# A change to a kernel

A Trainium2 kernel in raw Bass. Each change is traced through the code before it is run; then its result is given, and at the end why.

## The inputs

From the reference program:

~~~python
D_MODEL = 1024
BATCH = 1
SEQ = 256
DEPTH = 2
NSA_HEADS = 8
NSA_GROUPS = 2
NSA_HPG = NSA_HEADS // NSA_GROUPS
NSA_DK = 64
NSA_DV = 64
CMP_BLOCK = 32
CMP_STRIDE = 16
SLC_BLOCK = 64
N_SELECT = 16
WINDOW = 512
MLA_HEADS = 8
MLA_NOPE = 64
MLA_ROPE = 32
MLA_V = 64
MLA_Q_RANK = 384
MLA_KV_RANK = 256
ROPE_THETA = 10000.0
D_FF = 2816
N_MOD = 9
Q_BLOCK = 128
NORM_EPS = 1e-6
IN_SPLITS = (
    NSA_HEADS * NSA_DK,
    NSA_GROUPS * NSA_DK,
    NSA_GROUPS * NSA_DV,
    NSA_GROUPS * NSA_DK,
    NSA_GROUPS * NSA_DV,
    NSA_GROUPS * NSA_DK,
    NSA_GROUPS * NSA_DV,
    3 * NSA_HEADS,
    MLA_Q_RANK,
    MLA_KV_RANK,
    MLA_ROPE,
    2 * D_MODEL,
)
IN_TOTAL = sum(IN_SPLITS)
N_MIXERS = 2
N_A_LAYERS = (DEPTH + 1) // 2
N_B_LAYERS = DEPTH // 2
RMS_EPS = 1e-6
LRU_WIDTH = D_MODEL
LRU_HEADS = 4
LRU_BLOCK = LRU_WIDTH // LRU_HEADS
CONV_WIDTH = 4
LRU_C = 8.0
RWKV_HEAD = 64
RWKV_HEADS = D_MODEL // RWKV_HEAD
DECAY_LORA = 64
AAA_LORA = 64
GATE_LORA = 128
def setup_inputs(seed=0):
    out = dict(first_inputs(seed))
    for name, value in second_inputs(seed + 1).items():
        if name != "x":
            out[name + "_2"] = value
    return out
def setup_inputs(seed=0):
    import zlib
    import numpy as np
    out = dict(_drawn_inputs(seed))
    spreads = {}
    factors = {'cmpk_pe': 3.374,
     'mla_q_norm': 8.0,
     'mla_kv_norm': 5.332,
     'a_conv_b_2': 2.81,
     'a_gate_b_2': 8.0,
     'b_w1_2': 8.0,
     'b_w2_2': 8.0,
     'b_a0_2': 2.907,
     'b_a1_2': 2.999,
     'b_a2_2': 3.08,
     'b_gn_b_2': 33.685,
     'a_b_in_2': 3.126,
     'b_gn_g_2': 2.667}
    for name, (base, spread) in spreads.items():
        noise = np.random.default_rng([zlib.crc32(name.encode()), seed]).standard_normal(out[name].shape)
        drawn = base * np.exp(spread * noise) if base else spread * noise
        out[name] = __import__('jax').numpy.asarray(drawn.astype(out[name].dtype))
    for name, factor in factors.items():
        out[name] = (out[name] * factor).astype(out[name].dtype)
    return out
~~~

## The kernel

This version passes the check below. Parts that the changes do not touch are left out, as marked.

~~~python
import numpy as np
import concourse.bass as bass
from concourse import mybir
from contextlib import ExitStack
F32 = mybir.dt.float32
F32R = mybir.dt.float32r
ALU = mybir.AluOpType
ACT = mybir.ActivationFunctionType
AX = mybir.AxisListType
P = 128
D = 1024
S = 256
KD = D // P
QT = S // P
# ... lines 15 to 23 left out
NCMP = S // CMP_STRIDE - CMP_BLOCK // CMP_STRIDE + 1
NOPE, ROPE = 64, 32
# ... lines 26 to 36 left out
RH, RN = 16, 64
CH = 64
NCH = S // CH
LEVELS = 6
# ... lines 41 to 53 left out
def constant_columns():
    t = np.arange(S)
    c = {}
    c["ident"] = np.eye(P)
# ... lines 58 to 61 left out
    fold[NOPE:] = np.tile(np.eye(ROPE), (2, 2))
    c["fold"] = fold
    inv = np.float32(10000.0) ** (-np.arange(half, dtype=np.float32) / np.float32(half))
    ang = np.arange(S, dtype=np.float32)[None, :] * inv[:, None].astype(np.float32)
# ... lines 66 to 80 left out
    a, b = np.arange(CH)[:, None], np.arange(CH)[None, :]
    two = lambda m: np.concatenate([m, m], 0).reshape(P, -1)
    c["before"], c["upto"], c["eye"] = two(a < b), two(a <= b), two(a == b)
    c["levels"] = two(np.stack([(a >> n + 1 == b >> n + 1) & (a >> n & 1 == 0) & (b >> n & 1 == 1)
                                for n in range(LEVELS)], 1))
    c["within"] = np.tile((t % CH != 0).astype(float), (P, 1))
    c["head_of"] = np.kron(np.eye(2), np.ones((RN, 1)))
    return {k: v.astype(np.float32) for k, v in c.items()}
def packed(parts):
    at, n = {}, 0
    for k, w in parts:
        at[k] = (n, n + w)
        n += w
    return at, n
CONSTS = constant_columns()
ATTN = [k for k in CONSTS if k == "turn" or k.startswith(("causal", "alibi", "cmp"))]
DELTA = ["before", "upto", "eye", "levels", "within"]
# ... lines 98 to 111 left out
    def __init__(self, both):
        self.both = both
    def __getitem__(self, i):
        return self.both[:, i]
    def __iter__(self):
        return iter((self.both[:, 0], self.both[:, 1]))
FILLED = ("square_sums", "rstd", "head_sums", "head_spread", "chunk_used")
SHARED = {"root_part": "root", **{n: "bank_filled" for n in FILLED},
# ... lines 120 to 126 stand in the diff
        self.counts, self.events, self.sems = {}, {}, {}
        self.fixed = False
        self.taken = 0
    def sem(self, name):
        if name not in self.sems:
            self.sems[name] = self.ctx.enter_context(self.nc.semaphore(name))
        return self.sems[name]
    def did(self, name, key, also=(), by=1):
        kind = "bank_filled" if name.endswith("_raw") else SHARED.get(name, name)
        self.counts[kind] = self.counts.get(kind, 0) + by
        for event in ((name, key), *also):
            assert event not in self.events, event
            self.events[event] = (kind, self.counts[kind], self.taken)
        return self.sem(kind), by
    def of(self, name, key):
        if self.seen is None:
            return self.sem("first_writing"), 1
        sem, count, taken = self.seen[(name, key)]
        if (name, key) in self.events:
            taken = self.events[(name, key)][2]
        if not self.fixed:
            self.taken = max(self.taken, taken)
        return self.sem(sem), count
def program(nc, dram, out, seen, stream):
    ctx = ExitStack()
    with ctx:
        led = Ledger(nc, ctx, seen)
        did, of = led.did, led.of
        order = []
        kinds, split_no = [], {}
        def ahead(taken):
            free, taken = taken % 1 > 0, int(taken)
            last, n, cut = None, taken if free else max(taken - 1, 0), 0
            while n < len(kinds):
                if n >= taken and (cut == AHEAD + free or last is not None and n - last >= RING):
                    break
                if last is None:
                    last = n
# ... lines 165 to 189 left out
        stat = sb("stat", [P, 4, QT * RH])
# ... lines 191 to 224 left out
        key_tok = take(QT * 2 * ROPE).rearrange("p (t c) -> p t c", t=QT)
# ... lines 226 to 229 left out
        bank = ctx.enter_context(nc.psum_tensor("banks", [P, 8, 512], F32))
# ... lines 231 to 260 left out
        def by_head(i, n=1):
            return slots(i, n * KD * S).rearrange("p (q h m t) -> p q h m t", q=QT, h=RH, m=n)
        ar = slots(1, 2 * KD * S).rearrange("p (m k t) -> p m k t", m=2, k=KD)
        bt, kt_, v_t, g_t, bonus = slot[3:8]
        spare = nc.alloc_sbuf_tensor_at("spare", [P, KD * S], F32, offset=free_at)
        by_units = lambda x: x.rearrange("p (q h t) -> p q h t", q=QT, h=RH)
        xn_flat = xn[:, :, :].rearrange("p k t -> p (k t)")
        lab = by_units(xn_flat)
        b_rb, a_qv, pu = by_head(8, 2), by_head(10, 2), by_head(3, 2)
        k_tm, v_tm = by_head(12)[:, :, :, 0, :], by_head(13)[:, :, :, 0, :]
        lak, lrk = by_units(spare[:, :]), by_head(5)[:, :, :, 0, :]
        xit, xi, mi = by_head(1)[:, :, :, 0, :], by_head(3)[:, :, :, 0, :], by_head(4)[:, :, :, 0, :]
        yi = by_units(spare[:, :])
# ... lines 274 to 276 left out
        eh = [slice(0, CH), slice(CH, 2 * CH)]
# ... lines 278 to 282 left out
        xs_t = {j: (slot[3], slot[4])[at] for j, at in XS_AT.items()}
# ... lines 284 to 286 left out
        wide = {n: slots(i, QT * RH * RN) for n, i in (("kk", 5), ("bonus", 11), ("mean", 4), ("var", 5))}
        rkr_t, exp_plus = xn, slot[10]
# ... lines 289 to 291 left out
        def sum_tile(n, what, f):
            if what == SUM_A:
                return (sq if isinstance(n, int) else t_sq)[:, f, :]
            at = min(f, 1) + (f - 1) % 3 * (f > 0)
            if n == 6:
                return latent_n[:, at, :]
            return slot[10][:, (4 if what == SUM_C else 0) + at, :]
# ... lines 299 to 324 left out
        def cols(b, w=S, at=0):
            return bank[:, b, at:at + w]
        ident, ones, eps = const("ident"), const("ones"), const("eps")
# ... lines 328 to 352 left out
        GATE_PARTS = [(0, 2), (KD, KD + 2), (2, KD), (KD + 2, 2 * KD)]
# ... lines 354 to 377 left out
        def _(pe):
            led.taken, led.fixed = 0, True
            readers = {}
            def refill(*banks):
                for b in banks:
                    for event in readers.pop(b, ()):
                        pe.wait_ge(*of(*event))
# ... lines 385 to 394 left out
            def mm3(o, w, j, x, first, last):
                (wh, wl), (xh, xl) = w, x
                ks = slice(j * P, (j + 1) * P)
                mm(o, wl[:, ks], xh, first, False)
                mm(o, wh[:, ks], xl, False, False)
                return mm(o, wh[:, ks], xh, False, last)
            def mm_wide(b, w, j, x, k, first, last):
                (wh, wl), ks = w, slice(j * P, (j + 1) * P)
                mm(bank[:, b, :].rearrange("p (h t) -> p h t", h=2), wh[:, ks], x.both[:, :, k, :], first, False)
                return mm(cols(b), wl[:, ks], x.both[:, 0, k, :], False, last)
# ... lines 405 to 408 left out
            def mm(o, w, r, first, last):
                return nc.tensor.matmul(o, w, r, start=first, stop=last)
            def hold(b, n):
                refill(b)
                for _ in range(n):
                    mm(cols(b, P), ident, ident, True, True)
# ... lines 415 to 428 left out
            def squares_sum(n, k, kn, tts=range(QT)):
# ... lines 430 to 432 left out
                src = sq if isinstance(n, int) else t_sq
# ... lines 434 to 581 left out
            def mix(l, s, norm, next_norm):
# ... lines 583 to 608 left out
                at = 0
# ... lines 610 to 645 left out
                for t in range(QT):
                    pe.wait_ge(*of("key_tok", (l, t)))
# ... lines 648 to 748 left out
                def unit_transpose(u):
# ... lines 750 to 753 left out
                    for j in range(HPG):
                        for k in range(-(-w // P)):
                            n = min(P, w - k * P)
                            c = (j % 2) * S + k * P
                            mn = nc.tensor.transpose(bank[0:n, 4 + j // 2, c:c + P],
                                                     scores_of(u)[:, j, k * P:k * P + n], ident)
                    mn.then_inc(*did("prob_t_raw", (l, u)))
                    readers[4] = readers[5] = [("prob_t", (l, u))]
                def values(i):
                    q, us = PV[i]
                    refill(value_bank(i, 0), value_bank(i, 1))
# ... lines 765 to 790 left out
                def merge(m):
                    b = merge_bank(m)
                    refill(b)
# ... lines 794 to 821 left out
                for c in range(4):
                    for name, x, first in (("w_a", oa_hl, 0), ("w_b", ob_hl, 2)):
                        w, *used = cut(name, l * 4 + c)
                        if c == 0:
                            for i in range(first, first + 2):
# ... lines 827 to 882 left out
            def mem_values(i):
                for e in range(2):
                    bs = [2 * e, 2 * e + 1]
                    refill(*bs)
# ... lines 887 to 898 left out
            def cross(i):
# ... lines 900 to 904 left out
                for q in range(QT):
                    refill(4 + 2 * q, 5 + 2 * q)
# ... lines 907 to 915 left out
                for q in range(QT):
                    refill(4 + 2 * q, 5 + 2 * q)
                    pe.wait_ge(*of("mem_probs", (i, q)))
                    for h in range(MH):
                        for k in range(QT):
                            c = (h % 2) * S + k * P
                            mn = nc.tensor.transpose(bank[:, 4 + 2 * q + h // 2, c:c + P],
                                                     sc2[:, q, h, k * P:(k + 1) * P], ident)
# ... lines 924 to 928 left out
                for q in range(QT):
                    refill(2 * q, 2 * q + 1)
# ... lines 931 to 951 left out
            def head_sums(name, src, ready):
                refill(6)
                for k in range(KD):
                    pe.wait_ge(*of(ready, k))
                    for t in range(QT):
                        mn = mm(bank[:, 6, t * RH + 2 * k:t * RH + 2 * k + 2],
                                src[:, k, t * P:(t + 1) * P], const("head_of"), True, True)
                mn.then_inc(*did("head_sums", name))
                readers[6] = [("head_sums_read", name)]
            def head_spread(name, wait=0, at=0):
# ... lines 962 to 964 left out
                for k in range(KD):
                    b = at + k // 2
                    if k % 2 == 0:
                        refill(b)
                    for t in range(QT):
                        c = t * RH + 2 * k
                        mn = mm(cols(b, P, (k % 2) * S + t * P), wide[name][:, c * RN:(c + 2) * RN], ident,
# ... lines 972 to 975 left out
            def delta_mixer(i):
# ... lines 977 to 1005 left out
                head_sums("kk", kk_sq, "kk_sq")
                lora_up(5, P)
                pe.wait_ge(*of("xs_lower", (0, KD - 1)))
                for f, (name, n, done, readers_of) in enumerate(items(0)):
                    project(name, n, xs_hl[0], done, readers_of)
                    if f == 4:
                        head_spread("kk", at=4)
# ... lines 1013 to 1024 left out
            def delta_core():
                for k in range(KD):
                    pe.wait_ge(*of("rkv", (2, k)))
                for m, src in enumerate((v_t, ar[:, 0], bt, kt_)):
                    for q in range(QT):
                        b = 2 * (q % 2)
                        refill(b, b + 1)
                        for k in range(KD):
                            mn = nc.tensor.transpose(bank[:, b + k // 4, k % 4 * P:(k % 4 + 1) * P],
                                                     src[:, k, q * P:(q + 1) * P], ident)
                        mn.then_inc(*did("tm_raw", (m, q)))
                        readers[b] = readers[b + 1] = [("tm", (m, q))]
                    if m == 0:
                        head_spread("bonus", at=4)
                        pe.wait_ge(*of("ar", 0))
                        pe.wait_ge(*of("k_scaled", KD - 1))
                for n in range(4):
                    q, b = n // 2, 4 * (1 - n % 2)
                    refill(*range(b, b + 4))
                    for j in range(4):
                        k = 4 * (n % 2) + j
                        for m, src in enumerate((bt, kt_)):
                            for e in range(2):
# ... lines 1048 to 1055 stand in the diff
                def in_pairs(b, lhs, rhs, q, done, w=CH):
                    n = 512 // w
                    half = RH // 2
                    for first in range(2):
                        for j in range(half):
                            for e in range(2):
                                h = j + half * (first ^ e)
# ... lines 1063 to 1097 stand in the diff
                    pe.wait_ge(*of("inv_t", (LEVELS - 1, q)))
                    pe.wait_ge(*of("lakv", q))
                    pe.wait_ge(*of("tm", (1, q)))
                    in_pairs(b, xit, lambda e, q, h: a_qv[e, q, h, :, :], q, ("pu_raw", q), P)
                    readers[b] = readers[b + 1] = [("pu_front", q)]
                    readers[b + 2] = readers[b + 3] = [("pu_back", q)]
                def unit(c):
                    return eh[c % 2], c // 2
# ... lines 1106 to 1110 left out
                def gain(cs, bs):
                    refill(*bs)
                    for k in range(KD):
                        for p in range(2):
                            h = 2 * k + p
                            for m in range(2):
                                for c, b in zip(cs, bs):
# ... lines 1118 to 1120 left out
                                    mn = mm(bank[eh[p], b, k * CH:(k + 1) * CH], x, y, m == 0, m == 1)
# ... lines 1122 to 1125 left out
                refill(2, 3, 4, 5)
                for k in range(KD):
                    for p in range(2):
                        h = 2 * k + p
                        for c in (1, 2):
                            e, q = unit(c)
                            mn = mm(bank[eh[p], 2 * c + k // 4, k % 4 * P:(k % 4 + 1) * P], pu[e, q, h, 0, :],
# ... lines 1133 to 1137 left out
                refill(7)
                e, q = unit(3)
                for k in range(KD):
                    for p in range(2):
                        h = 2 * k + p
                        mn = mm(bank[eh[p], 7, k * CH:(k + 1) * CH], pu[e, q, h, 0, :], b_rb[e, q, h, 1, :],
# ... lines 1144 to 1146 left out
                def own(cs, bs):
                    refill(*bs)
                    for k in range(KD):
                        for p in range(2):
                            h = 2 * k + p
                            for m in range(2):
                                for c, b in zip(cs, bs):
# ... lines 1154 to 1156 left out
                                    mn = mm(bank[eh[p], b, k * CH:(k + 1) * CH], x, y, m == 0, m == 1)
# ... lines 1158 to 1160 left out
                def through(c, lhs, rhs, b, done):
                    for first in range(2):
                        for j in range(KD // 2):
                            for p in range(2):
                                k = j + KD // 2 * (first ^ p)
                                mn = mm(bank[eh[p], b + k // 4, j * CH:(j + 1) * CH],
                                        lhs(eh[p], k), rhs(eh[p], k), True, True)
                    mn.then_inc(*did(done, c))
                own((0, 1), (0, 1))
                for c in (1, 2):
                    b = 2 if c == 1 else 4
                    refill(b, b + 1)
# ... lines 1173 to 1178 left out
                for c in range(1, NCH):
                    b = 2 * (c - 1)
                    refill(b, b + 1)
                    pe.wait_ge(*of("y_read", c))
                    pe.wait_ge(*of("state", c))
                    ts = slice(c * CH, (c + 1) * CH)
                    through(c, lambda e, k: state[e, c, k, :], lambda e, k: y_read[e, k, ts], b, "y_state_raw")
# ... lines 1186 to 1197 left out
        def _(dve):
# ... lines 1199 to 1223 left out
            def due(name, key):
                event = of(name, key)
                if not starting[0]:
                    work_ahead(ahead(int(led.taken)))
                return event
# ... lines 1229 to 1232 left out
            def lower(dst, k, src, upper, done, also=()):
                dve.wait_ge(*due(*upper))
                V.tensor_tensor(dst[1][:, k, :], src, dst[0][:, k, :].bitcast(F32), ALU.subtract
# ... lines 1236 to 1650 left out
            def delta_mixer(i):
# ... lines 1652 to 1662 left out
                dve.wait_ge(*due("head_root", "kk"))
                step(V.tensor_scalar(stat[:, 0, :], stat[:, 0, :], 1e-12, None, ALU.max))
                step(V.reciprocal(stat[:, 0, :], stat[:, 0, :]))
                widen("kk", 0)
# ... lines 1667 to 1671 left out
                for b in range(4):
                    dve.wait_ge(*due("head_spread", ("kk", b)))
                    dve.wait_ge(*due("kk", 2 * b + 1))
                    ks, ps = pair(4 + b)
                    ks = slice(2 * b, 2 * b + 2)
                    V.tensor_tensor(kk_t[:, ks, :], kk_t[:, ks, :], ps, ALU.mult).then_inc(
                        *did("head_used", ("kk", b)))
                dve.wait_ge(*due("exp_plus", 0))
# ... lines 1680 to 1686 left out
                dve.wait_ge(*due("kk_a", 3))
                step(V.tensor_tensor(bt, aa_t, kt_, ALU.mult), [("b_scaled", 0)])
                dve.wait_ge(*due("rkv", (2, 2)))
                step(V.tensor_tensor(ar[:, 1], r_t, exp_plus, ALU.mult))
                dve.wait_ge(*due("rkv", (2, 3)))
                dve.wait_ge(*due("exp_before", 0))
                V.scalar_tensor_tensor(ar[:, 0], kk_t, -1.0, sg_t, ALU.mult, ALU.mult).then_inc(*did("ar", 0))
                dve.wait_ge(*due("head_sums", "bonus"))
                step(V.tensor_copy(stat[:, 1, :], bank[:, 6, 0:QT * RH]), [("head_sums_read", "bonus")])
# ... lines 1696 to 1703 left out
                def used(name, m, out_t, src, op):
                    for b in range(4):
                        dve.wait_ge(*due("head_spread", (name, b)))
                        ks, ps = pair(b)
                        V.tensor_tensor(out_t[:, ks, :], src[:, ks, :], ps, op).then_inc(
                            *did("head_used", (name, b)))
                dve.wait_ge(*due("head_sums", "mean"))
                step(V.tensor_scalar(stat[:, 2, :], bank[:, 6, 0:QT * RH], 1.0 / RN, None, ALU.mult),
# ... lines 1712 to 1715 left out
                step(V.tensor_scalar(stat[:, 3, :], bank[:, 6, 0:QT * RH], 1.0 / RN, GN_EPS, ALU.mult, ALU.add),
# ... lines 1717 to 1731 left out
            def delta_core():
                def of_heads(x, n):
                    return x.rearrange("p q (k r) t -> p q r k t", r=2)[:, n // 2, :, 4 * (n % 2):4 * (n % 2) + 4, :]
                def mask(name):
                    return const(name).unsqueeze(1).unsqueeze(1).broadcast_to((P, 2, 4, CH))
                for n in range(4):
                    b = 4 * (1 - n % 2)
                    dve.wait_ge(*due("mats_raw", n))
                    ps = bank[:, b:b + 4, :].rearrange("p (r b) (k m w t) -> p m w r (b k) t", r=2, k=2, m=2, w=2)
                    V.tensor_copy(of_heads(lab, n), ps[:, 0, 0]).then_inc(*did("lab", n))
                    V.tensor_tensor(of_heads(lak, n), ps[:, 1, 0], mask("before"), ALU.mult).then_inc(
                        *did("mats_part", (n, 0)))
                    V.tensor_tensor(of_heads(lrk, n), ps[:, 1, 1], mask("upto"), ALU.mult).then_inc(
                        *did("mats_part", (n, 1)))
                    V.tensor_tensor(of_heads(b_rb[:, :, :, 1, :], n), ps[:, 0, 1], mask("upto"), ALU.mult).then_inc(
                        *did("mats_part", (n, 2), also=[("mats", n)]))
                def unit_banks(b):
# ... lines 1749 to 1767 stand in the diff
                    V.tensor_copy(pu[:, q, 8:16], bank[:, b:b + 2, :].rearrange("p b (h m t) -> p (b h) m t", m=2, t=CH)
                                  ).then_inc(*did("pu_back", q))
                def chunk_bank(b):
                    return bank[:, b, :].rearrange("p (k t) -> p k t", t=CH)
                def decay_of(c):
                    return bcast(w_end[:, :, c], CH)
                dve.wait_ge(*due("gain_raw", (0, 1)))
# ... lines 1775 to 1778 left out
                both = lambda c: bank[:, 2 * c:2 * c + 2, :].rearrange("p b (k m t) -> p m (b k) t", m=2, t=CH)
                eye = bcast_mid(const("eye"), KD)
                V.tensor_tensor(carry[:, 1], both(1)[:, 0], eye, ALU.add).then_inc(*did("carry", 1))
                V.tensor_tensor(carry[:, 2], both(2)[:, 0], eye, ALU.add).then_inc(*did("carry", 2))
                for c in (1, 2):
                    ts = slice(c * CH, (c + 1) * CH)
                    V.tensor_tensor(y_read[:, :, ts], both(c)[:, 1], ar[:, 1, :, ts], ALU.add).then_inc(
# ... lines 1786 to 1788 left out
                for c in (1, 2):
                    b = 2 if c == 1 else 4
                    dve.wait_ge(*due("step_raw", c))
                    ps = bank[:, b:b + 2, 0:S].rearrange("p b (k t) -> p b k t", t=CH)
                    at = lambda x: x.rearrange("p (b k) t -> p b k t", b=2)
                    step(V.tensor_tensor(at(state[:, c + 1]), ps, at(decay_of(c)), ALU.mult), [("step_scaled", c)])
# ... lines 1795 to 1800 left out
                    if c == 1:
                        ts = slice(3 * CH, 4 * CH)
                        dve.wait_ge(*due("y_read_raw", 3))
                        V.tensor_tensor(y_read[:, :, ts], chunk_bank(7), ar[:, 1, :, ts], ALU.add).then_inc(
                            *did("y_read", 3))
                for c in range(1, NCH):
                    b = 2 * (c - 1)
                    ts = slice(c * CH, (c + 1) * CH)
                    dve.wait_ge(*due("y_state_raw", c))
                    dve.wait_ge(*due("own", c))
                    ps = bank[:, b:b + 2, 0:S].rearrange("p b (k t) -> p b k t", t=CH)
                    x = xn[:, :, ts].rearrange("p (b k) t -> p b k t", b=2)
# ... lines 1813 to 1833 left out
        def _(act):
# ... lines 1835 to 1837 left out
            def work_ahead(upto):
                led.fixed = True
                for n in range(worked[0], upto):
                    worked[0] = n + 1
                    if kinds[n] == "cut":
# ... lines 1843 to 1846 left out
                        A.activation(w_hi[:, j % SPLITS, :], ring[:, n % RING, :], ACT.Copy).then_inc(
                            *did("weight_upper", j))
                led.fixed = False
            def due(name, key):
                event = of(name, key)
                if not starting[0]:
                    work_ahead(ahead(led.taken))
                return event
            def upper(dst, k, src, ready, done):
                act.wait_ge(*due(*ready))
                A.activation(dst[0][:, k, :], src, ACT.Copy).then_inc(*did(*done))
            def gain_square(n, f, src, gain):
                if f > 3:
                    act.wait_ge(*due("sum_added", (n, SUM_B, f - 3)))
                A.activation(sum_tile(n, SUM_B, f), src, ACT.Square, scale=gain).then_inc(
# ... lines 1862 to 1886 left out
            def ffn(s):
                for f in range(KF + 2):
                    if f < KF:
# ... lines 1890 to 1893 left out
                        A.activation(gu[:, f % 4], bank[:, b:b + 2, S:2 * S], ACT.Copy).then_inc(
# ... lines 1895 to 1906 left out
            def mix(l, s):
                for i in range(KQ + KKV):
                    act.wait_ge(*due("in_raw", (l, i)))
                    A.activation(latent[:, i, :], cols(held["in_raw", (l, i)]), ACT.Copy).then_inc(*did("latent", (l, i)))
                    A.activation(wk[:, i, :], cols(held["in_raw", (l, i)]), ACT.Square).then_inc(*did("squares", (("m", l), i)))
                for i in range(2, 4):
                    act.wait_ge(*due("in_raw", (l, 5 + i)))
                    A.activation(kv_t[:, i, :], cols(held["in_raw", (l, 5 + i)]), ACT.Copy).then_inc(*did("kv_attn", (l, i)))
                root_of(("m", l), (QRANK, KVRANK))
                for i in range(HPG):
                    act.wait_ge(*due("in_raw", (l, 9 + i)))
                    A.activation(q_t[:, i, :], cols(held["in_raw", (l, 9 + i)]), ACT.Copy, scale=DK ** -0.5).then_inc(
                        *did("q", (l, i)))
                act.wait_ge(*due("tok_raw", (l, 2)))
                for t in range(QT):
                    A.activation(vsw[:, t, :], cols(held["tok_raw", (l, t)], 2 * P), ACT.Copy).then_inc(
# ... lines 1923 to 1925 left out
                    A.activation(key_tok[:, t, 0:ROPE], cols(held["tok_raw", (l, t)], ROPE, 2 * P + 3 * HEADS), ACT.Copy
                                 ).then_inc(*did("key_copied", (l, t)))
                    for e in range(2):
                        A.activation(key_tok[:, t, ROPE + e * HALF:ROPE + (e + 1) * HALF],
                                     cols(held["tok_raw", (l, t)], HALF, 2 * P + 3 * HEADS + (1 - e) * HALF), ACT.Copy
                                     ).then_inc(*did("key_swapped", (l, t, e), also=[("key_tok", (l, t))] if e else []))
                act.wait_ge(*due("key_raw", l))
                A.activation(rope_k[NOPE:P, :], bank[NOPE:P, held["key_raw", l], 0:S], ACT.Copy).then_inc(
                    *did("rope_key", l))
                for j in range(HEADS // 4):
                    act.wait_ge(*due("uk_raw", (l, j)))
                    for e in range(2):
                        A.activation(kh[0:DK, 4 * j + e:4 * j + 4:2, :],
                                     bank[DK * e:DK * e + DK, held["uk_raw", (l, j)], :].rearrange(
                                         "p (h t) -> p h t", h=2), ACT.Copy).then_inc(
# ... lines 1941 to 1944 left out
                def query(p2):
                    act.wait_ge(*(of if p2 < 2 else due)("uq_raw", (l, p2)))
                    A.activation(qh[:, 2 * p2:2 * p2 + 2, :],
                                 bank[:, 4 + p2, :].rearrange("p (h t) -> p h t", h=2), ACT.Copy,
# ... lines 1949 to 1960 left out
                def merge(m):
                    act.wait_ge(*due("merge_raw", (l, m)))
                    A.activation(gm[:, m, :], cols(merge_bank(m)), ACT.Copy).then_inc(*did("merge", (l, m)))
                def back(u):
                    kind, g, q = UNITS[u]
                    n, kk = (NCMP, 1) if kind == "cmp" else (P, q + 1)
# ... lines 1967 to 1969 left out
                    A.activation(probs_of(u)[0:n, :, 0:kk, :],
                                 bank[0:n, 4:6, :].rearrange("p b (j k q) -> p (b j) k q", j=2, k=2)[:, :, 0:kk, :],
                                 ACT.Copy).then_inc(*did("prob_t", (l, u)))
                def out_t(i):
# ... lines 1974 to 1976 left out
                    for g in range(GROUPS):
                        r = slice(DK * g, DK * g + DK)
                        A.activation(o[r, :, q * P:(q + 1) * P],
                                     bank[r, value_bank(i, g), :].rearrange("p (j q) -> p j q", j=HPG), ACT.Copy
                                     ).then_inc(*did("attn_upper", (l, i, g)))
                def merge_gate(part):
                    if part == 0:
                        act.wait_ge(*due("merge", (l, MERGE - 1)))
                    first, end = GATE_PARTS[part]
                    a = gm[:, first:end, :]
# ... lines 1987 to 2040 left out
            def evac(raw, key, dst, done, func=ACT.Copy, ps=None, **more):
# ... lines 2042 to 2093 left out
            def cross(i):
# ... lines 2095 to 2105 left out
                for e in range(2):
                    act.wait_ge(*due("mem_v_raw", (i, e)))
                    b = held["mem_v_raw", (i, e)]
                    A.activation(v2[:, :, e * 512:(e + 1) * 512], bank[:, b:b + 2, :], ACT.Copy).then_inc(
                        *did("mem_v", (i, e)))
                for q in range(QT):
                    act.wait_ge(*due("mem_prob_t_raw", (i, q)))
                    A.activation(pt2[:, q, 0:2, :, :],
                                 bank[:, 4 + 2 * q, :].rearrange("p (j k q) -> p j k q", j=2, k=2),
                                 ACT.Copy).then_inc(*did("mem_prob_t_a", (i, q)))
                for q in range(QT):
                    act.wait_ge(*due("mem_out_raw", (i, q)))
                    A.activation(o2_hl[0][:, :, q * P:(q + 1) * P],
                                 bank[:, 2 * q:2 * q + 2, :].rearrange("p b (f q) -> p (b f) q", f=4),
                                 ACT.Copy).then_inc(*did("mem_out_upper", (i, q)))
                mixed((i, 1), (i, 3), ln(i, 3))
            def mlp(i):
                for j in range(KF2 // 2 + 2):
                    if j < KF2 // 2:
# ... lines 2125 to 2128 left out
                        A.activation(up2[:, j % 4], bank[:, b:b + 2, S:2 * S], ACT.Copy).then_inc(
                            *did("up2_half", (i, j)))
                    if j >= 2:
                        f = 2 * (j - 2)
                        act.wait_ge(*due("hidden2", (i, j - 2)))
                        A.activation(hid2_hl[0][:, f:f + 2, :], up2[:, (j - 2) % 4], ACT.Copy).then_inc(
# ... lines 2135 to 2137 left out
            def delta_mixer(i):
# ... lines 2139 to 2158 left out
                lora(4, RN, ACT.Copy)
# ... lines 2160 to 2162 left out
                for f in range(KD):
# ... lines 2164 to 2166 left out
                    A.activation(k_t[:, f, :], ps, ACT.Copy).then_inc(*did("rkv", (1, f)))
# ... lines 2168 to 2175 left out
                act.wait_ge(*due("head_sums", "kk"))
                A.activation(stat[:, 0, :], bank[:, 6, 0:QT * RH], ACT.Sqrt).then_inc(
                    *did("head_root", "kk", also=[("head_sums_read", "kk")]))
# ... lines 2179 to 2184 left out
                for f in range(KD):
                    if f == 0:
                        act.wait_ge(*due("decay_sum", KD - 1))
                        A.activation(kt_, xn[:, :, :], ACT.Exp, scale=E_HALF).then_inc(*did("exp_minus", 0))
                        A.activation(exp_plus, xn[:, :, :], ACT.Exp, scale=-E_HALF).then_inc(*did("exp_plus", 0))
                    elif f == 2:
                        act.wait_ge(*due("before_sum", KD - 1))
                        A.activation(sg_t, sg_t, ACT.Exp, scale=-E_HALF)
                        act.wait_ge(*due("exp_plus", 0))
                        A.activation(w_end[:, :, :], exp_plus.rearrange("p k (c t) -> p k c t", t=CH)[:, :, :, CH - 1],
                                     ACT.Copy).then_inc(*did("exp_before", 0))
# ... lines 2196 to 2207 left out
            def delta_core():
                for m, dst in enumerate((v_tm, a_qv[:, :, :, 0, :], b_rb[:, :, :, 0, :], k_tm)):
                    for q in range(QT):
                        b = 2 * (q % 2)
                        act.wait_ge(*due("tm_raw", (m, q)))
                        A.activation(dst[:, q], bank[:, b:b + 2, :].rearrange("p b (h t) -> p (b h) t", t=CH),
                                     ACT.Copy).then_inc(*did("tm", (m, q)))
                def unit_banks(b):
# ... lines 2216 to 2226 stand in the diff
                    A.activation(pu[:, q, 0:8], bank[:, b:b + 2, :].rearrange("p b (h m t) -> p (b h) m t", m=2, t=CH),
                                 ACT.Copy).then_inc(*did("pu_front", q))
                for cs, bs in (((0, 1), (0, 1)), ((2, 3), (6, 7))):
                    act.wait_ge(*due("own_raw", cs))
                    for c, b in zip(cs, bs):
                        A.activation(xn[:, :, c * CH:(c + 1) * CH],
                                     bank[:, b, :].rearrange("p (k t) -> p k t", t=CH), ACT.Copy).then_inc(
# ... lines 2234 to 2266 left out
        def _(pool):
# ... lines 2268 to 2315 left out
            for i in range(DEPTH):
                if i == 1:
# ... lines 2318 to 2321 left out
                    for k in range(KD):
                        pool.wait_ge(*of("rkv", (1, k)))
                        G.tensor_tensor(kk_t[:, k, :], k_t[:, k, :], vec("k_k", k).broadcast_to((P, S)), ALU.mult).then_inc(
                            *did("kk", k))
                    for k in range(KD):
# ... lines 2327 to 2329 left out
                        pool.wait_ge(*of("kk", k))
                        pool.wait_ge(*of("k_gain", k))
                        G.tensor_tensor(k_t[:, k, :], k_t[:, k, :], k_gain[:, k, :], ALU.mult).then_inc(
                            *did("k_mixed", k))
                    for b in range(4):
                        pool.wait_ge(*of("head_used", ("kk", b)))
                        ks = slice(2 * b, 2 * b + 2)
                        G.tensor_tensor(aa_t[:, ks, :], kk_t[:, ks, :], aa_t[:, ks, :], ALU.mult).then_inc(
                            *did("kk_a", b))
                    pool.wait_ge(*of("b_scaled", 0))
# ... lines 2340 to 2352 stand in the diff
                sums((i, 1))
                added((i, 1))
                sums((i, 2))
                for q in range(QT):
                    pool.wait_ge(*of("mem_rden", (i, q)))
                    G.tensor_tensor(sc2[:, q], sc2[:, q], bcast(den[:, q, :], S), ALU.mult).then_inc(
                        *did("mem_probs", (i, q)))
                sums((i, 3))
# ... lines 2361 to 2451 left out
~~~

## The check

Each version is built for the chip and then run in the instruction-level simulator with its race detector on. The run must end, and the outputs must be finite and agree with the reference within bounds. A version can fail by a data race, a semaphore race, a deadlock, NaN or inf, wrong values, a read of memory that it has not written, or a refusal by the build. The simulator fills memory that was never written with NaN and refuses most reads of bytes that still belong to an earlier tile.

## Change 1, to the kernel above

~~~diff
--- before.py
+++ after.py
@@ -120,7 +120,17 @@
           **{n: "half_copied" for n in ("gate_up_half", "up2_half", "mixed_half")},
           **{n: "halves_added" for n in ("gate_up", "up2", "mixed")},
           "xs_part": "xs_upper", "mu_rest": "gain_product", "k_gain": "lora_out", "k_mixed": "kk",
-          "kk_a": "kk", "key_copied": "key_tok", "key_swapped": "key_tok", "exp_before": "exp_plus"}
+          "kk_a": "kk", "key_copied": "key_tok", "key_swapped": "key_tok", "exp_before": "exp_plus", "inv_t_copied": "y_inv"}
+def turn_of(n):
+    return 0 if n % 2 else 4
+def y_bank(n, q):
+    return turn_of(n) ^ (0 if q == 0 else 4 if n == 1 else 6)
+def t_bank(n, q):
+    return turn_of(n) ^ (4 if q else 2)
+def i_bank(n, q):
+    return turn_of(n) ^ (4 * (n == LEVELS - 1) + 2 * q)
+def inv_t_done(n, q):
+    return ("inv_t_copied" if q == 0 and n else "inv_t"), (n, q)
 class Ledger:
     def __init__(self, nc, ctx, seen):
         self.nc, self.ctx, self.seen = nc, ctx, seen
@@ -1048,8 +1058,14 @@
                                 ts = slice(q * P + e * CH, q * P + (e + 1) * CH)
                                 for p in range(2):
                                     at = j % 2 * S + m * P
-                                    mn = mm(bank[eh[e], b + 2 * p + j // 2, at:at + P], src[eh[p], k, ts],
-                                            ar[eh[p], :, k, ts], True, True)
+                                    b2 = b + 2 * p + j // 2
+                                    if m == 0 and p == 1:
+                                        for w in range(2):
+                                            mn = mm(bank[eh[e ^ 1 ^ w], b2, at + w * CH:at + (w + 1) * CH],
+                                                    src[eh[p], k, ts], ar[eh[p], w, k, ts], True, True)
+                                    else:
+                                        mn = mm(bank[eh[e], b2, at:at + P], src[eh[p], k, ts],
+                                                ar[eh[p], :, k, ts], True, True)
                     mn.then_inc(*did("mats_raw", n))
                     for bb in range(b, b + 4):
                         readers[bb] = [("mats", n)]
@@ -1063,35 +1079,65 @@
                                 mn = mm(bank[eh[e], b + h // n, h % n * w:(h % n + 1) * w],
                                         lhs[eh[e], q, h, :], rhs(eh[e], q, h), True, True)
                     mn.then_inc(*did(*done))
-                for q in range(QT):
-                    b = 4 + 2 * q
+                def in_quads(outs, last):
+                    for first in range(2):
+                        for j in range(RH // 4):
+                            for f in range(2):
+                                for e in range(2):
+                                    h = 2 * j + f + RH // 2 * (first ^ e)
+                                    for b, flip, lhs, rhs in outs:
+                                        mn = mm(bank[eh[e ^ (f & flip)], b + h // 8, h % 8 * CH:(h % 8 + 1) * CH],
+                                                lhs(eh[e], h), rhs(eh[e], h), True, True)
+                    mn.then_inc(*did(*last))
+                def own_values(q, b):
                     refill(b, b + 1)
                     pe.wait_ge(*of("mats", 2 * q + 1))
                     pe.wait_ge(*of("tm", (0, q)))
                     in_pairs(b, lak, lambda e, q, h: v_tm[e, q, h, :], q, ("lakv_raw", q))
                     readers[b] = readers[b + 1] = [("lakv", q)]
-                for n in range(LEVELS):
+                own_values(0, 4)
+                for q in range(QT):
+                    b, bt2 = (0, 6)[q], (2, 4)[q]
+                    refill(b, b + 1, bt2, bt2 + 1)
+                    pe.wait_ge(*of("level", (0, q)))
+                    in_quads([(b, 0, lambda e, h: mi[e, q, h, :], lambda e, h: ident[e, e]),
+                              (bt2, 1, lambda e, h: ident[e, e], lambda e, h: mi[e, q, h, :])], ("y_raw", (0, q)))
+                    readers[b] = readers[b + 1] = [("inv", (0, q))]
+                    readers[bt2] = readers[bt2 + 1] = [("inv_t", (0, q))]
+                own_values(1, 2)
+                def first_product(n, q):
+                    b = y_bank(n, q)
+                    refill(b, b + 1)
+                    pe.wait_ge(*of("level", (n, q)))
+                    pe.wait_ge(*of("inv", (n - 1, q)))
+                    in_quads([(b, 1, lambda e, h: mi[e, q, h, :], lambda e, h: xi[e, q, h, :])], ("y_raw", (n, q)))
+                    readers[b] = readers[b + 1] = [("y_inv", (n, q))]
+                def turned_over(n, q):
+                    b = t_bank(n, q)
+                    refill(b, b + 1)
+                    pe.wait_ge(*of("inv", (n - 1, q)))
+                    in_quads([(b, 1, lambda e, h: xi[e, q, h, :], lambda e, h: ident[e, e])],
+                             ("inv_t_raw", (n - 1, q)))
+                    readers[b] = readers[b + 1] = [inv_t_done(n - 1, q)]
+                for n in range(1, LEVELS):
+                    first_product(n, 0)
+                    if n > 1:
+                        turned_over(n, 0)
+                        turned_over(n, 1)
+                    first_product(n, 1)
                     for q in range(QT):
-                        b = 2 * q
+                        b = i_bank(n, q)
                         refill(b, b + 1)
-                        pe.wait_ge(*of("level", (n, q)))
-                        if n:
-                            pe.wait_ge(*of("inv", (n - 1, q)))
-                            in_pairs(b, mi, lambda e, q, h: xi[e, q, h, :], q, ("y_raw", (n, q)))
-                            readers[b] = readers[b + 1] = [("y_inv", (n, q))]
+                        pe.wait_ge(*of("y_inv", (n, q)))
+                        pe.wait_ge(*of(*inv_t_done(n - 1, q)))
+                        if n < LEVELS - 1:
+                            in_quads([(b, 1, lambda e, h: xit[e, q, h, :], lambda e, h: yi[e, q, h, :])],
+                                     ("inv_raw", (n, q)))
+                            readers[b] = readers[b + 1] = [("inv", (n, q))]
                         else:
-                            in_pairs(b, mi, lambda e, q, h: ident[e, e], q, ("y_raw", (n, q)))
-                            readers[b] = readers[b + 1] = [("inv", (n, q))]
-                    for q in range(QT if n else 0):
-                        pe.wait_ge(*of("y_inv", (n, q)))
-                        pe.wait_ge(*of("inv_t", (n - 1, q)))
-                        if n < LEVELS - 1:
-                            refill(4, 5)
-                            in_pairs(4, xit, lambda e, q, h: yi[e, q, h, :], q, ("inv_raw", (n, q)))
-                            readers[4] = readers[5] = [("inv", (n, q))]
-                        refill(6, 7)
-                        in_pairs(6, yi, lambda e, q, h: xit[e, q, h, :], q, ("inv_t_raw", (n, q)))
-                        readers[6] = readers[7] = [("inv_t", (n, q))]
+                            in_quads([(b, 0, lambda e, h: yi[e, q, h, :], lambda e, h: xit[e, q, h, :])],
+                                     ("inv_t_raw", (n, q)))
+                            readers[b] = readers[b + 1] = [("inv_t", (n, q))]
                 for q in range(QT):
                     b = 4 * q
                     refill(*range(b, b + 4))
@@ -1749,19 +1795,22 @@
                     return bank[:, b:b + 2, :].rearrange("p b (h t) -> p (b h) t", t=CH)
                 eye = bcast_mid(const("eye"), RH)
                 for q in range(QT):
-                    dve.wait_ge(*due("level", (0, q)))
-                    V.tensor_tensor(xit[:, q], mi[:, q], eye, ALU.add).then_inc(*did("inv_t", (0, q)))
                     dve.wait_ge(*due("y_raw", (0, q)))
-                    V.tensor_tensor(xi[:, q], unit_banks(2 * q), eye, ALU.add).then_inc(*did("inv", (0, q)))
+                    V.tensor_tensor(xi[:, q], unit_banks(6 * q), eye, ALU.add).then_inc(*did("inv", (0, q)))
+                    V.tensor_tensor(xit[:, q], unit_banks(2 + 2 * q), eye, ALU.add).then_inc(*did("inv_t", (0, q)))
                 for n in range(1, LEVELS):
+                    if n > 1:
+                        dve.wait_ge(*due("inv_t_raw", (n - 1, 1)))
+                        V.tensor_copy(xit[:, 1], unit_banks(t_bank(n, 1))).then_inc(*did("inv_t", (n - 1, 1)))
                     for q in range(QT):
                         if n < LEVELS - 1:
                             dve.wait_ge(*due("inv_raw", (n, q)))
-                            V.tensor_tensor(xi[:, q], unit_banks(4), xi[:, q], ALU.add).then_inc(
+                            V.tensor_tensor(xi[:, q], unit_banks(i_bank(n, q)), xi[:, q], ALU.add).then_inc(
                                 *did("inv", (n, q)))
-                        dve.wait_ge(*due("inv_t_raw", (n, q)))
-                        V.tensor_tensor(xit[:, q], unit_banks(6), xit[:, q], ALU.add).then_inc(
-                            *did("inv_t", (n, q)))
+                        else:
+                            dve.wait_ge(*due("inv_t_raw", (n, q)))
+                            V.tensor_tensor(xit[:, q], unit_banks(i_bank(n, q)), xit[:, q], ALU.add).then_inc(
+                                *did("inv_t", (n, q)))
                 for q in range(QT):
                     b = 4 * q + 2
                     dve.wait_ge(*due("pu_raw", q))
@@ -2216,11 +2265,15 @@
                     return bank[:, b:b + 2, :].rearrange("p b (h t) -> p (b h) t", t=CH)
                 for q in range(QT):
                     act.wait_ge(*due("lakv_raw", q))
-                    A.activation(a_qv[:, q, :, 1, :], unit_banks(4 + 2 * q), ACT.Copy).then_inc(*did("lakv", q))
+                    A.activation(a_qv[:, q, :, 1, :], unit_banks(4 - 2 * q), ACT.Copy).then_inc(*did("lakv", q))
                 for n in range(1, LEVELS):
                     for q in range(QT):
                         act.wait_ge(*due("y_raw", (n, q)))
-                        A.activation(yi[:, q], unit_banks(2 * q), ACT.Copy).then_inc(*did("y_inv", (n, q)))
+                        A.activation(yi[:, q], unit_banks(y_bank(n, q)), ACT.Copy).then_inc(*did("y_inv", (n, q)))
+                        if n > 1 and q == 0:
+                            act.wait_ge(*due("inv_t_raw", (n - 1, 0)))
+                            A.activation(xit[:, 0], unit_banks(t_bank(n, 0)), ACT.Copy).then_inc(
+                                *did("inv_t_copied", (n - 1, 0)))
                 for q in range(QT):
                     b = 4 * q
                     act.wait_ge(*due("pu_raw", q))
@@ -2340,13 +2393,13 @@
                     for k in range(KD):
                         G.tensor_tensor(kt_[:, k, :], kt_[:, k, :], k_t[:, k, :], ALU.mult).then_inc(
                             *did("k_scaled", k))
-                    for n in range(4):
-                        pool.wait_ge(*of("lab", n))
                     for n in range(LEVELS):
                         for q in range(QT):
                             if n:
                                 pool.wait_ge(*of("y_raw", (n - 1, q)))
-                                pool.wait_ge(*of("inv_t", (0, q)))
+                            else:
+                                pool.wait_ge(*of("mats_raw", 3))
+                                pool.wait_ge(*of("lab", 2 * q + 1))
                             lv = const("levels")[:, n * CH:(n + 1) * CH]
                             G.tensor_tensor(mi[:, q], lab[:, q], bcast_mid(lv, RH), ALU.mult).then_inc(
                                 *did("level", (n, q)))
~~~

### Trace

1. The diff, hunk by hunk.
- Names: `inv_t_copied` joins semaphore `y_inv`; `turn_of`, `y_bank`, `t_bank`, `i_bank` and `inv_t_done` are added.
- PE mats: for `m == 0 and p == 1` one 128-column matmul becomes two of 64, with the w=0 half written to `eh[e ^ 1]`.
- PE levels: `in_quads`, `own_values`, `first_product` and `turned_over` replace the old loop over banks 0-7.
- DVE: level 0 reads banks 0/6 (xi) and 2/4 (xit). Later xit[:,1] is a copy, and the last level adds.
- ACT: lakv comes from banks 4 and 2, yi from `y_bank`, and xit[:,0] is copied from `t_bank(n,0)`.
- Pool: the four `lab` waits become `mats_raw 3` plus `lab 2q+1`, and the `inv_t (0,q)` wait goes.

2. Partition layout. Is the flip of odd heads consistent? Call N "chunk c in half c" and F "odd heads in half c^1". Mats puts w=0, p=1 in `eh[e^1]`, so lab is F. The w=1 part stays in `eh[e]`, so b_rb is N. `m == 1` is untouched, so lak and lrk are N. Bank `b+2p+j//2` is decoded by `r=2` as p, and h = 2k+p, so parity agrees. `levels` is made by `two`, equal in both halves, so mi is F.
- Level 0: mi.T@ident, flip 0, gives xi in F. ident.T@mi, flip 1, gives xit in N.
- Level n: mi (F) with xi (F), flip 1, gives yi in N. xit (N) with yi (N), flip 1, gives xi in F.
- `turned_over`: xi with ident, flip 1, gives xit in N.
- Last level: yi with xit, flip 0, gives N, added to N.

Then pu uses xit with a_qv, both N. In `in_quads` h = 2j+f+8·(first^e), whose parity is f. For j=0..3 this covers all 16 heads in each half.

3. Mathematics. The old code updated xit by yi.T@xit at every level. The new one transposes the finished xi, giving the same matrix. At n=5 xi is not updated, and xit is updated by the old formula from `(4,q)`. The values agree.

4. Bank tables.
- n=1: y 0,4; i 0,2.
- n=2: y 4,2; t 6,0; i 4,6.
- n=3: y 0,6; t 2,4; i 0,2.
- n=4: y 4,2; t 6,0; i 4,6.
- n=5: y 0,6; t 2,4; i 4,6.

5. Start-up. `own_values(0,4)` refills 4,5 after `mats 2`. Level 0 q=0 uses 0-1 and 2-3 after `mats 3`. q=1 uses 6-7 (mats 2) and 4-5 (`lakv 0`). DVE reads `6*q` = 0,6 and `2+2*q` = 2,4, which match. `own_values(1,2)` waits for `inv_t (0,0)`, and ACT reads `4-2*q` = 4,2.

6. First and middle trips. At n=1, y0 takes bank 0 after `inv (0,0)` and y1 bank 4 after `inv_t (0,1)`. i0 takes bank 0 after `y_inv (1,0)` and i1 bank 2 after `lakv 1`. At n=2, y0/4 follows `y_inv (1,1)`, t0/6 `inv (0,1)`, t1/0 `inv (1,0)` and y1/2 `inv (1,1)`. i0/4 follows `y_inv (2,0)` and i1/6 `inv_t_copied (1,0)`. At n=3, y0/0 follows `inv_t (1,1)`, t0/2 `y_inv (2,1)`, t1/4 `inv (2,0)` and y1/6 `inv (2,1)`. Each reader name is the engine event that really reads the bank.

7. Last trip. At n=5, i0 takes bank 4 after `inv_t (4,1)`, the reader of t1. i1 takes bank 6 after `y_inv (5,1)`. The pu step refills 0-3 after `y_inv (5,0)` and `inv_t_copied (4,0)`, then 4-7 after `inv_t (5,q)`.

8. SBUF overwrites. mi shares slot 4 with `kt_`. Can Pool write it while mats still read `kt_`? `pool.wait_ge(*of("mats_raw", 3))` covers all of them. At level n, `y_raw (n-1,q)` is the last mi read, since DVE no longer reads mi. xi overlays `bt` and is written only after y_raw(0,q), behind the same wait. yi overlays `lak`, and y_raw(1,0) is issued after both own_values. The Trainium skill's tensor engine page says MATMULs start and complete in program order, so yi and xit reads at n-1 precede the raw event that permits overwriting. `lab 2q+1` implies lab 2q, both DVE counts on one semaphore.

9. Semaphores. `inv_t_copied` and `y_inv` are incremented by ACT alone, `inv_t` by DVE alone, and `_raw` events by PE. Keys are unique: `inv_t` has (0,0),(0,1),(1..4,1),(5,0),(5,1), and the copied name (1..4,0). No count can be met by another engine's increment.

10. Deadlock. For n=2, PE issues y0,t0,t1,y1,i0,i1. ACT serves y0,t0,y1 and DVE serves t1,i0,i1. t1 needs inv(1,1), DVE's last act of n=1. i0 needs ACT's y0 and t0. Pool's level(2,q) needs y_raw(1,q). No cycle appears, and other n repeat this.

11. Row tiles. Mats with p=1 stays in banks b+2,b+3, while p=0 stays in b,b+1, so tiles do not share a bank. In `in_quads` with flip, f=0 writes (b, half 0) and (b+1, half 1). f=1 writes (b, half 1) and (b+1, half 0). At the turn of `first`, the last matmul (j=3,f=1,e=1) writes bank b+1 half 0 from rows 64-127. The next (first=1,j=0,f=0,e=0) writes bank b+1 half 0 from rows 0-63. Old `in_pairs` changed quadrant there. The PSUM page says different row tiles into one bank × quadrant at once collide on the chip. Bytes are disjoint and issue and completion are in order, so data cannot be swapped. Only overlap in time is at stake, and no printed line puts a wait between the two. Whether the simulator's detector counts this pair is not settled by the code. This step stays open.

12. Legality. The new operands have 64 rows and 64 columns, starting at partition 0 or 64. Every matmul is single with start and stop set, so cleared written-bits harm nothing. ACT and DVE read fp32 PSUM into SBUF. DVE's adds take one PSUM input.

13. Weighing. Layout, banks, overwrites, counts and order all close. The riskiest new access is the flipped write at the turn of `first`, closed for data only by in-order matmul completion. If row-tile bank sharing is reported, the failure would be a PSUM conflict, B. The forecast leans to a pass, with that doubt held large.

Verdict before the run: it passes the check (chance of passing: 60 in 100).

### Result

The version failed with a data race.

~~~text
PsumBankConflict: PSUM bank conflict (core 0): PE WRITE(banks) and the earlier PE WRITE(banks) both use PSUM bank 3, partitions 0-31, and nothing orders them: the earlier instruction is PE instruction #10798 and engine PE is only synchronized with PE instructions through #10734. PSUM collision: two Tensor Engine matmuls from different row tiles (stationary operands at SBUF partitions 64 and 0, tiling mode 64x64) write the same PSUM bank quadrant (partitions 0-63 and 0-63) without ordering. The PE array runs different row tiles of one tiling mode concurrently; on trn2 this is NRT error 1004 (PSUM_COLLISION) at 4 or more fp32 columns per matmul and silently wrong sums at 1-2 columns.
Prior Instruction I-14297 :  PE Matmult out=[dt.float32@banks_set+1984:[[4096, 64], [1, 64]]] in=[dt.float32@heap_set+1844160:[[28672, 64], [1, 64]], dt.float32@consts_set+20736:[[323, 64], [1, 64]]] start_tensor_calc=True stop_tensor_calc=True tile_size=(64, 64) tile_position=(64, 0) 
Current Instruction I-14299 :  PE Matmult out=[dt.float32@banks_set+1536:[[4096, 64], [1, 64]]] in=[dt.float32@heap_set+8704:[[28672, 64], [1, 64]], dt.float32@consts_set:[[323, 64], [1, 64]]] start_tensor_calc=True stop_tensor_calc=True tile_size=(64, 64) tile_position=(0, 0) 
~~~

## Trying a fix

Step 11 left this open. Bank 3 is `bt2 + 1` at level 0, `q = 0`: PE I-14297 (head 15, rows 64-127) and I-14299 (head 8, rows 0-63) both write half 0, at the turn of `first`. One row tile per bank half is needed, so the flip must follow `h // 8`, not parity.

~~~diff
--- before.py
+++ after.py
@@ -1060,5 +1060,5 @@
                                     at = j % 2 * S + m * P
                                     b2 = b + 2 * p + j // 2
-                                    if m == 0 and p == 1:
+                                    if m == 0 and n % 2 == 1:
                                         for w in range(2):
                                             mn = mm(bank[eh[e ^ 1 ^ w], b2, at + w * CH:at + (w + 1) * CH],
@@ -1085,5 +1085,5 @@
                             for f in range(2):
                                 for e in range(2):
-                                    h = 2 * j + f + RH // 2 * (first ^ e)
+                                    h = 2 * j + first + RH // 2 * f
                                     for b, flip, lhs, rhs in outs:
                                         mn = mm(bank[eh[e ^ (f & flip)], b + h // 8, h % 8 * CH:(h % 8 + 1) * CH],
~~~

Now `f` equals `h // 8`, so bank `b + f`, half `e ^ (f & flip)` takes only row tile `e`, and four tile positions still alternate. In mats, `n % 2 == 1` flips exactly heads 8-15, and its banks still separate by `p`. Readers, counts and waits stay. The risks are a detector that counts whole banks, against which the old `in_pairs` speaks, and a fault hidden behind the first one in the long level schedule. Chance of passing: 87 in 100.

The patched version passed the check.

The run confirms that one row tile per bank half clears the message, and finds no hidden fault; the patched version was not run on a chip. It cures the fault and keeps the flips. Given up: `e` 0 and 1 now write one bank's two halves in turn, which `first ^ e` kept to different banks. "the flip must follow `h // 8`" is too strong: banks split by parity, with readers reordered, would also do.

## Why change 1 failed

The rule is in the message and on the Trainium skill's PSUM page: matmuls of different row tiles of one tiling mode may not write one bank × quadrant unordered. Before the change `in_pairs` used `eh[e]` for operands and output alike, so each half was written from its own row tile.

A chip is at risk too: both sources give error 1004 at 4 or more fp32 columns, and each matmul has 64. Whether this exact pair overlaps in time there was not run.

The trace in hindsight. Step 11 reached the exact pair, then left it open with "Whether the simulator's detector counts this pair is not settled by the code", and step 13 leaned to a pass. The rule it had just cited needed no further evidence: two row tiles, one bank × quadrant, no wait. Its phrase "Only overlap in time is at stake" treated the hazard as minor, though in-order start and completion do not prevent overlap, and the Trainium skill's tensor engine page has row tiles running concurrently. The words "closed for data only" in step 13 left the collision itself open, so its sentence "Layout, banks, overwrites, counts and order all close" is false for the banks.

Step 11 also named one bank only. Bank b has the same turn: head 7 writes half 1 from rows 0-63 and head 0 then writes it from rows 64-127, in every call with flip 1. Its list of halves for f=0 and f=1 holds only for first=0. With first=1, f=0 writes (b, half 1) and (b+1, half 0), and f=1 writes (b, half 0) and (b+1, half 1), so all four bank halves change row tile between the two values of `first`. "Old `in_pairs` changed quadrant there" is true, but the old protection held for the whole call and not only at the turn. The patched version restores it.

To carry over. When a change alters where matmuls write or the order in which they are issued, list the row tile for each PSUM bank × quadrant across every loop turn. Two matmuls from different row tiles of one tiling mode that write there with nothing ordering them can collide, even on disjoint columns and although matmuls start and complete in program order.
